# A change to a kernel

A Trainium2 kernel in raw Bass. Each change is traced through the code before it is run; then its result is given, and at the end why.

## The inputs

From the reference program:

~~~python
D_MODEL = 1024
BATCH = 1
SEQ = 1024
DEPTH = 2
DEC_BATCH = 8
DEC_SEQ = 4
PAST_LEN = 1024
PAGE_SIZE = 128
N_MIXERS = 2
N_CONV_LAYERS = (DEPTH + 1) // 2
N_ATTN_LAYERS = DEPTH // 2
CONV_WIDTH = 31
CONV_HIST = CONV_WIDTH - 1
N_HEADS = 16
HEAD_DIM = D_MODEL // N_HEADS
Q_BLOCK = 128
D_FF = ((8 * D_MODEL + 3 * 256 - 1) // (3 * 256)) * 256
EPS = 1e-6
FORGET_BIAS_MEAN = 3.0
kernel_name = "conformer_conv_fox_hybrid_step"
_drawn_inputs = setup_inputs
def setup_inputs(seed: int = 0) -> dict:
    key = jax.random.key(seed)
    ks = jax.random.split(key, 24)
    D, H, F, K = D_MODEL, N_HEADS, D_FF, CONV_WIDTH
    NC, NA = N_CONV_LAYERS, N_ATTN_LAYERS
    n_pages = PAST_LEN // PAGE_SIZE
    n_used = DEC_BATCH * n_pages
    n_phys = n_used + max(1, n_used // 4)
    nrm = jax.random.normal
    f32 = jnp.float32
    page_table = jax.random.permutation(ks[0], n_phys)[:n_used].reshape(DEC_BATCH, n_pages).astype(jnp.int32)
    return {
        "x_prompt": nrm(ks[1], (BATCH, SEQ, D), f32),
        "x_sample": nrm(ks[2], (DEC_BATCH, DEC_SEQ, D), f32),
        "state_conv": 0.5 * nrm(ks[3], (NC, DEC_BATCH, CONV_HIST, D), f32),
        "cache_k": nrm(ks[4], (NA, n_phys, PAGE_SIZE, H, HEAD_DIM), f32),
        "cache_v": nrm(ks[5], (NA, n_phys, PAGE_SIZE, H, HEAD_DIM), f32),
        "cache_logf": jax.nn.log_sigmoid(FORGET_BIAS_MEAN + nrm(ks[6], (NA, n_phys, PAGE_SIZE, H), f32)),
        "page_table": page_table,
        "norm_mix_g": 1.0 + 0.02 * nrm(ks[7], (DEPTH, D), f32),
        "norm_ffn_g": 1.0 + 0.02 * nrm(ks[8], (DEPTH, D), f32),
        "norm_final_g": 1.0 + 0.02 * nrm(ks[9], (D,), f32),
        "conv_w_in": nrm(ks[10], (NC, D, 2 * D), f32) * D ** -0.5,
        "conv_b_in": 0.02 * nrm(ks[11], (NC, 2 * D), f32),
        "conv_w_dw": nrm(ks[12], (NC, K, D), f32) * K ** -0.5,
        "conv_b_dw": 0.02 * nrm(ks[13], (NC, D), f32),
        "conv_ln_g": 1.0 + 0.02 * nrm(ks[14], (NC, D), f32),
        "conv_ln_b": 0.02 * nrm(ks[15], (NC, D), f32),
        "conv_w_out": nrm(ks[16], (NC, D, D), f32) * D ** -0.5,
        "conv_b_out": 0.02 * nrm(ks[17], (NC, D), f32),
        "attn_w_in": nrm(ks[18], (NA, D, 3 * D + H), f32) * D ** -0.5,
        "attn_b_f": FORGET_BIAS_MEAN + nrm(ks[19], (NA, H), f32),
        "attn_w_out": nrm(ks[20], (NA, D, D), f32) * D ** -0.5,
        "ffn_w_gu": nrm(ks[21], (DEPTH, D, 2 * F), f32) * D ** -0.5,
        "ffn_w_down": nrm(ks[22], (DEPTH, F, D), f32) * F ** -0.5,
    }
def setup_inputs(seed=0):
    import zlib
    import numpy as np
    out = dict(_drawn_inputs(seed))
    spreads = {}
    factors = {'norm_ffn_g': 3.063,
     'norm_final_g': 8.007,
     'conv_b_in': 2.744,
     'conv_ln_g': 3.696,
     'conv_ln_b': 3.955,
     'cache_logf': 7.917,
     'conv_b_out': 4.556}
    for name, (base, spread) in spreads.items():
        noise = np.random.default_rng([zlib.crc32(name.encode()), seed]).standard_normal(out[name].shape)
        drawn = base * np.exp(spread * noise) if base else spread * noise
        out[name] = __import__('jax').numpy.asarray(drawn.astype(out[name].dtype))
    for name, factor in factors.items():
        out[name] = (out[name] * factor).astype(out[name].dtype)
    return out
~~~

## The kernel

This version passes the check below. Parts that the changes do not touch are left out, as marked.

~~~python
from contextlib import ExitStack
import concourse.bass as bass
from concourse import mybir
F32 = mybir.dt.float32
FR = mybir.dt.float32r
I32 = mybir.dt.int32
ALU = mybir.AluOpType
ACT = mybir.ActivationFunctionType
AX = mybir.AxisListType
ds = bass.ds
P = 128
NEG = -1.0e30
def hybrid_step(nc, x_prompt, x_sample, state_conv, cache_k, cache_v, cache_logf, page_table,
# ... lines 14 to 18 left out
    D = x_prompt.shape[2]
    SEQ = x_prompt.shape[1]
    NREQ, TNEW = x_sample.shape[0], x_sample.shape[1]
    NS = NREQ * TNEW
    T = SEQ + NS
    C = D // P
    NB = 3
    BW = T // NB
    NT = SEQ // P
    F = ffn_w_down.shape[1]
    FC = F // P
    KW = conv_w_dw.shape[1]
    HIST = KW - 1
    H = cache_k.shape[3]
# ... lines 33 to 44 left out
    R_MIX, R_FFN, R_FIN, R_BIN, R_BDW, R_LNG, R_LNB, R_BOUT, R_DW = 0, 2, 4, 5, 7, 8, 9, 10, 11
    NPAR = R_DW + KW
    with ExitStack() as ctx:
        def sem(name):
            return ctx.enter_context(nc.semaphore(name))
        where = {}
        def at(name, shape, dt, offset):
            size = 4
            for n in shape[1:]:
                size *= n
            assert offset % 32 == 0 and offset + size <= 229376, (name, offset, size)
            where[name] = (offset, size)
            return nc.alloc_sbuf_tensor_at(name, shape, dt, offset=offset)
        def after(name, pad=32):
            o, s = where[name]
            return (o + s + pad - 1) // pad * pad
# ... lines 61 to 67 left out
        zero = at("zero", [P, 1], F32, after("epst"))
        X = at("X", [P, C, T], F32, after("zero"))
        ssq = at("ssq", [P, NB, BW], F32, after("X"))
        rs = at("rs", [P, NB, BW], F32, after("ssq"))
        sq = at("sq", [P, NB, BW], F32, after("rs"))
        tm = at("tm", [P, 3, BW], F32, after("sq"))
# ... lines 74 to 76 left out
        xhi = at("xhi", [P, C, T], FR, after("wlo"))
        xlo = at("xlo", [P, C, T], FR, after("xhi"))
# ... lines 79 to 81 left out
        H0 = where["hhi"][0]
        ht = at("ht", [P, NB, BW], F32, after("hlo"))
        xin = at("xin", [P, NT, D], F32, H0)
        xsin = at("xsin", [NS, D], F32, after("xin"))
        hin = at("hin", [NREQ * HIST // 2, 2, D], F32, after("xsin"))
        prow = at("prow", [NPAR, D], F32, where["xlo"][0])
        ycv = at("ycv", [P, C, T], F32, H0)
        u = at("u", [P, ULEN], F32, after("ycv"))
# ... lines 90 to 101 stand in the diff
        stg = at("stg", [P, 2, T], F32, after("Vt"))
        ktok = at("ktok", [P, 2, NT, P], F32, after("stg"))
        kns = at("kns", [NS, D], F32, where["tm"][0])
        newqk = at("newqk", [P, 3 * C, NS], F32, after("ktok"))
        own = at("own", [P, C, H], F32, after("newqk"))
# ... lines 107 to 121 stand in the diff
        den = at("den", [P, 16], F32, after("nmx"))
        rden = at("rden", [P, 16], F32, after("den"))
# ... lines 124 to 130 stand in the diff
        ka = at("ka", [DH + 1, 2, SEQ], F32, after("qa"))
        pr = at("pr", [P, 2, SEQ], F32, after("ka"))
        pt = at("pt", [P, 2, SEQ], F32, after("pr"))
        on = at("on", [P, NT, P], F32, where["tm"][0])
        OT = at("OT", [P, C, T], F32, where["xlo"][0])
        PAST = NPG * P
        kr = at("kr", [P, 4, D], F32, where["stg"][0])
        assert after("kr") <= where["newqk"][0]
# ... lines 139 to 156 left out
        k_scr = nc.dram_tensor("k_scr", (D, SEQ), F32).ap()
        c_scr = nc.dram_tensor("c_scr", (H, SEQ), F32).ap()
        cb_scr = nc.dram_tensor("cb_scr", (NREQ * H, NPG * P), F32).ap()
        PS = ctx.enter_context(nc.psum_tensor("PS", [P, 8, 512], F32))
        s_const = sem("s_const")
# ... lines 162 to 170 left out
        mm = sem("mm")
        ev = [sem("ev0"), sem("ev1")]
# ... lines 173 to 178 left out
        n_sqrt = sem("n_sqrt")
        n_rec = sem("n_rec")
        n_tm = sem("n_tm")
        n_hi = sem("n_hi")
        n_lo = sem("n_lo")
        l_mm = sem("l_mm")
        l_d = sem("l_d")
# ... lines 186 to 191 stand in the diff
        st_out = sem("st_out")
        h_hi = sem("h_hi")
        out_st = sem("out_st")
        out_st2 = sem("out_st2")
        f_ld = sem("f_ld")
        f_hi = sem("f_hi")
        f_lo = sem("f_lo")
        f_mm = sem("f_mm")
        f_z = sem("f_z")
        f_e = sem("f_e")
        nqk = sem("nqk")
        stg_st = [sem("stg_st0"), sem("stg_st1")]
        kt_tr = sem("kt_tr")
# ... lines 205 to 263 left out
        PAIRS_FFN = sum(GROUPS) + len(GROUPS) * PAIRS_OUT
        Q_CONV_IN = 0
        Q_CONV_OUT = Q_CONV_IN + C
        Q_FFN0 = Q_CONV_OUT + PAIRS_OUT
        Q_ATTN_IN = Q_FFN0 + PAIRS_FFN
        Q_ATTN_OUT = Q_ATTN_IN + 3 * C // 2
        Q_FFN1 = Q_ATTN_OUT + PAIRS_OUT
        Q_END = Q_FFN1 + PAIRS_FFN
        EV = [Q_CONV_IN, Q_CONV_OUT]
# ... lines 273 to 279 stand in the diff
            return q * NB + (b + 1 - NB * EV[s])
        def past(eng, s, value):
            if not isinstance(value, int) or value > 0:
                eng.wait_ge(s, value)
        QK, QV = Q_ATTN_IN + C // 2, Q_ATTN_IN + C
        NTAU = 2 * NT
# ... lines 286 to 288 left out
        def tok(t):
            return slice(t * P, (t + 1) * P) if t < NT else slice(LAST, T)
# ... lines 291 to 295 left out
        def _(sp):
# ... lines 297 to 301 left out
            def load_unit(s, w, row0, kc, col):
                src = w[row0:row0 + kc * P, ds(col, P)].rearrange("(k p) f -> p k f", p=P)
                dst = wraw[:, s, 0:kc * P].rearrange("p (k f) -> p k f", f=P)
                sp.dma_start(dst, src).then_inc(w_ld[s], 16)
# ... lines 306 to 343 left out
            sp.dma_start(wfr[:, :, :], attn_w_in[0][:, 3 * D:3 * D + H].rearrange("(k p) h -> p k h", p=P)
                         ).then_inc(f_ld, 16)
            sp.dma_start(bf[:, :], attn_b_f.broadcast_to([P, H])).then_inc(f_ld, 16)
            sp.dma_start(ptab[:, :], page_table.rearrange("(a b) n -> a (b n)", a=1)).then_inc(f_ld, 16)
            load_pairs(Q_ATTN_IN + 2, 2, attn_w_in[0], 0, C,
                       lambda i: (i * (2 * P) + 4 * P, i * (2 * P) + 5 * P))
            sp.wait_ge(f_ld, 48)
# ... lines 351 to 356 stand in the diff
                    load_unit(s, attn_w_in[0], 0, C, i * (2 * P) + (D + s * P))
                for j in range(NPG):
                    v = page(i * NPG + j)
                    sp.dma_start(lc[:, j, ds(i, 1), :], cache_logf[0][ds(v, 1)].rearrange("a p h -> p a h")
                                 ).then_inc(lc_ld, 16)
            load_pairs(Q_ATTN_OUT, 2, attn_w_out[0], 0, C, two)
            sp.wait_ge(mm, Q_ATTN_OUT * 2 * NB)
            for s in range(2):
                sp.wait_ge(stg_st[s], 16 * C)
            sp.wait_ge(c_st, 16)
            def load_head(i, s):
                h = i * 2 + s
                sp.dma_start(qa[0:DH, s, :], q_scr[ds(h * DH, DH), :]).then_inc(a_ld[s], 16)
                sp.dma_start(ka[0:DH, s, :], k_scr[ds(h * DH, DH), :]).then_inc(a_ld[s], 16)
                sp.dma_start(ka[DH:DH + 1, s, :], c_scr[ds(h, 1), :]).then_inc(a_ld[s], 16)
# ... lines 372 to 426 left out
        def _(pool):
            nc.gpsimd.memset(ident[:, :], 0.0).then_inc(s_const, 1)
            nc.gpsimd.memset(ones[:, :], 1.0).then_inc(s_const, 1)
            nc.gpsimd.memset(epst[:, :], EPS).then_inc(s_const, 1)
            nc.gpsimd.memset(cmask[:, :], 0.0).then_inc(s_const, 1)
            pool.wait_ge(s_const, 4)
            nc.gpsimd.affine_select(out=ident[:, :], in_=ident[:, :], compare_op=ALU.not_equal, fill=1.0,
                                    base=0, pattern=[[-1, P]], channel_multiplier=1).then_inc(s_const, 1)
            nc.gpsimd.affine_select(out=upper[:, :], in_=ones[:, :], compare_op=ALU.is_ge, fill=0.0,
                                    base=0, pattern=[[1, P]], channel_multiplier=-1).then_inc(s_const, 1)
            nc.gpsimd.affine_select(out=below[:, :], in_=ones[:, :], compare_op=ALU.is_gt, fill=0.0,
                                    base=0, pattern=[[-1, P]], channel_multiplier=1).then_inc(s_const, 1)
            nc.gpsimd.affine_select(out=cmask[:, :], in_=cmask[:, :], compare_op=ALU.is_ge, fill=NEG,
                                    base=0, pattern=[[-1, P]], channel_multiplier=1).then_inc(s_const, 1)
            nc.gpsimd.affine_select(out=m01[:, :, :], in_=ones[0:NS, 0:NS].rearrange("p (b t) -> p b t", t=TNEW),
                                    compare_op=ALU.is_ge, fill=0.0, base=0, pattern=[[-TNEW, NREQ], [0, TNEW]],
                                    channel_multiplier=1).then_inc(s_const, 1)
            pool.wait_ge(s_const, 9)
            nc.gpsimd.affine_select(out=m01[:, :, :], in_=m01[:, :, :],
                                    compare_op=ALU.is_ge, fill=0.0, base=0, pattern=[[TNEW, NREQ], [1, TNEW]],
# ... lines 447 to 472 stand in the diff
                for j in range(NPG):
                    pool.wait_ge(v_hi, b * NPG + (j + 1))
                    past(pool, v_mm, b * NPG + (j - 1))
                    pool.nop(nofuse=True)
                    nc.gpsimd.tensor_tensor(Vl[:, j % 2, :], vr[:, j % 2, :], Vh[:, j % 2, :].bitcast(F32),
                                            ALU.subtract).then_inc(v_lo, 1)
            value_lows(0)
            with pool.Fori(1, NREQ) as b:
# ... lines 481 to 484 left out
        def _(pe):
            def unit(q, s, kc, hi, lo, before=None, conv=False):
                pe.wait_ge(w_lo, q * 2 + (s + 1))
                for b in range(NB):
                    if conv:
                        if not isinstance(q, int) or q > 0:
                            pe.wait_ge(ev[0], seen(0, q - 1, b))
                    elif not isinstance(q, int) or q > EV[s]:
                        pe.wait_ge(ev[s], seen(s, q - 1, b))
                    out = PS[:, NB * s + b, 0:BW]
                    for k in range(kc):
                        if before:
                            before(b, k)
                        wh, wl = whi[:, s, k * P:(k + 1) * P], wlo[:, s, k * P:(k + 1) * P]
                        nc.tensor.matmul(out, wh, hi[:, k, blk(b)], start=(k == 0), stop=False)
                        nc.tensor.matmul(out, wl, hi[:, k, blk(b)], start=False, stop=False)
                        m = nc.tensor.matmul(out, wh, lo[:, k, blk(b)], start=False, stop=(k == kc - 1))
                    m.then_inc(mm, 1)
# ... lines 503 to 513 left out
            def norm_sums(r):
                for b in range(NB):
                    pe.wait_ge(s_ssq, PIECES * (r + 1) - (NB - 1 - b))
                    if b == 2:
                        pe.wait_ge(n_sqrt, NORM_OF_RMS[r] * NB + 1)
# ... lines 519 to 524 left out
            def ffn(q, n_norm):
                for gi, g in enumerate(GROUPS):
                    pairs(q, g, C, xhi, xlo, normed(n_norm) if gi == 0 else None)
                    q += g
                    def hidden(b, k, last=g - 1, done=q - 1):
                        if b == 0 and k == 0:
                            pe.wait_ge(ev[0], seen(0, done - 1, NB - 1))
                        if k == last:
                            pe.wait_ge(ev[0], seen(0, done, b))
                    pairs(q, PAIRS_OUT, g, hhi, hlo, hidden)
                    q += PAIRS_OUT
            pe.wait_ge(s_const, 8)
# ... lines 537 to 560 left out
            pe.wait_ge(n_sqrt, NB)
# ... lines 562 to 574 left out
            pe.wait_ge(c_done, C)
# ... lines 576 to 584 left out
            for b in range(NB):
                for c in range(C):
                    pe.wait_ge(l_sq, b * C + c + 1)
                    nc.tensor.matmul(PS[:, 3 + b, 0:BW], ones[:, :], sq[:, tmi(b, c), :],
                                     start=(c == 0), stop=(c == C - 1)).then_inc(l_mm, 1)
            pe.wait_ge(l_d, PIECES)
            pe.wait_ge(n_sqrt, 2 * NB)
            pairs(Q_CONV_OUT, PAIRS_OUT, C, xhi, xlo, normed(1))
            norm_sums(1)
# ... lines 594 to 607 stand in the diff
                m = (q - QK) * 2 + s
                for half in range(2):
                    past(pe, kt_ev, m * 2 + (half - 1))
                    for j in range(4):
# ... lines 612 to 620 stand in the diff
                keys_tr(q - 1, 1)
                unit(q, 1, C, xhi, xlo)
                keys_tr(q, 0)
            keys_tr(QV - 1, 1)
            def new_tr(u0, done):
                pe.wait_ge(nqk, u0 + C)
                for half in range(2):
                    pe.wait_ge(kt_ev, done + half - 1)
                    for j in range(4):
                        m = nc.tensor.transpose(PS[0:NS, 6 + half, j * P:(j + 1) * P],
# ... lines 631 to 637 stand in the diff
                for j in range(i):
                    nc.tensor.matmul(PS[:, 6, i * H:(i + 1) * H], ones[:, :], Lf[:, j, :], start=False,
                                     stop=(j == i - 1))
            nc.tensor.matmul(PS[0:NS, 6, NT * H:(NT + 1) * H], m01[:, :, :].rearrange("p b t -> p (b t)"),
                             Lnew[:, :], start=True, stop=True).then_inc(c_mm, 1)
            unit(QV, 0, C, xhi, xlo)
# ... lines 644 to 668 left out
            for s in range(2):
                pe.wait_ge(ev[s], seen(s, Q_ATTN_OUT - 1, NB - 1))
# ... lines 671 to 676 left out
            def probs_tr(base, t):
                pe.wait_ge(a_exp, base + (t + 1))
# ... lines 679 to 683 left out
            def values(i, base, t):
                pe.wait_ge(a_pt, base + (t + 1))
# ... lines 686 to 704 left out
            def prompt_pair(i):
                base = i * NTAU
# ... lines 707 to 729 left out
            prompt_pair(0)
            with pe.Fori(1, C) as i:
                prompt_pair(i)
            probs_tr((C - 1) * NTAU, NTAU - 1)
            values(C - 1, (C - 1) * NTAU, NTAU - 2)
            outputs_tr(C - 1, 0)
# ... lines 736 to 742 stand in the diff
                past(pe, k_lo, n - 1)
                if j == 1:
                    past(pe, d_s, b * 4)
                if j == 3:
                    past(pe, p_lo, b * 2)
                for c in range(C):
# ... lines 749 to 836 left out
        def _(act):
            def hi_part(q, s):
                act.wait_ge(w_ld[s], q * 16 + 16)
                nc.scalar.activation(whi[:, s, :], wraw[:, s, :], ACT.Copy).then_inc(w_hi, 1)
            def next_hi(q, s):
                act.wait_ge(mm, q * (2 * NB) + (NB * s + NB))
                hi_part(q + 1, s)
            def norm_hi(n, b):
                for c in range(C):
                    act.wait_ge(n_tm, (n * NB + b) * C + c + 1)
                    nc.scalar.activation(xhi[:, c, blk(b)], tm[:, tmi(b, c), :], ACT.Copy).then_inc(n_hi, 1)
            def rms_apply(r):
                n = NORM_OF_RMS[r]
                for b in range(NB):
                    act.wait_ge(n_mm, r * NB + b + 1)
                    nc.scalar.activation(rs[:, b, :], PS[:, 6 + b % 2, 0:BW], ACT.Sqrt,
                                         bias=epst[:, 0:1], scale=1.0 / D).then_inc(n_sqrt, 1)
                    norm_hi(n, b)
            def residual(q0, n, r, more=True):
                def pair(q, prep):
                    for s in range(2):
                        for b in range(NB if r is not None else 0):
                            act.wait_ge(ev[s], seen(s, q, b))
# ... lines 860 to 871 left out
            def ffn(q, r, more=True):
                for gi, g in enumerate(GROUPS):
                    with act.Fori(q, q + g) as i:
                        for b in range(NB):
                            act.wait_ge(mm, i * (2 * NB) + (b + 1))
                            act.wait_ge(ev[0], seen(0, i - 1, b))
                            nc.scalar.activation(ht[:, b, :], PS[:, b, 0:BW], ACT.Silu).then_inc(gate, 1)
                        next_hi(i, 0)
                        for b in range(NB):
                            act.wait_ge(ev[1], seen(1, i, b))
                            act.nop(nofuse=True)
                            nc.scalar.activation(hhi[:, ds(i - q, 1), blk(b)].rearrange("p a t -> p (a t)"),
                                                 ht[:, b, :], ACT.Copy).then_inc(h_hi, 1)
# ... lines 885 to 890 left out
            for t in range(NT + 1):
                act.wait_ge(s_xin[1], t + 1)
                n = P if t < NT else NS
                nc.scalar.activation(X[:, 4:8, t * P:t * P + n],
                                     PS[:, 3 + t % 3, 0:4 * n].rearrange("p (c t) -> p c t", t=n),
                                     ACT.Copy).then_inc(s_xev[1], 1)
            for c in range(C):
                for b in range(NB):
# ... lines 899 to 903 left out
                    nc.scalar.activation(sq[:, b, :], X[:, c, blk(b)], ACT.Square).then_inc(s_sq, 1)
# ... lines 905 to 907 left out
            def glu(q):
                next_hi(q, 0)
                for b in range(NB):
                    act.wait_ge(mm, q * (2 * NB) + (NB + b + 1))
                    if not isinstance(q, int) or q > 0:
                        act.wait_ge(ev[0], seen(0, q - 1, b))
                    act.nop(nofuse=True)
                    nc.scalar.activation(ht[:, b, :], PS[:, NB + b, 0:BW], ACT.Sigmoid,
                                         bias=par[:, ds(q, 1), R_BIN + 1:R_BIN + 2].rearrange("p a b -> p (a b)")
                                         ).then_inc(gate, 1)
                next_hi(q, 1)
            glu(0)
            with act.Fori(1, C) as q:
                glu(q)
            act.wait_ge(st_tr, 1)
            nc.scalar.activation(ustate[:, 4 * P:8 * P], PS[0:HIST + NS, 7, :], ACT.Copy).then_inc(st_ev, 1)
            act.wait_ge(st_ev, 2)
            act.dma_start(conv_state_prompt[0, 0], ustate[0:HIST, :]).then_inc(st_out, 16)
            act.dma_start(conv_state_sample[0][:, HIST - TNEW:HIST, :],
                          ustate[HIST:HIST + NS, :]).then_inc(st_out, 16)
            act.dma_start(conv_state_sample[0][:, 0:HIST - TNEW, :],
                          state_conv[0][:, TNEW:HIST, :]).then_inc(out_st2, 16)
            for b in range(NB):
                for c in range(C):
# ... lines 932 to 935 left out
                    nc.scalar.activation(sq[:, tmi(b, c), :], ycv[:, c, blk(b)], ACT.Square).then_inc(l_sq, 1)
            for b in range(NB):
                act.wait_ge(l_mm, NB + (b + 1) * C)
                nc.scalar.activation(rs[:, b, :], PS[:, 3 + b, 0:BW], ACT.Sqrt,
                                     bias=epst[:, 0:1], scale=1.0 / D).then_inc(n_sqrt, 1)
            for b in range(NB):
                for c in range(C):
# ... lines 943 to 947 left out
                    nc.scalar.activation(xhi[:, c, blk(b)], tm[:, tmi(b, c), :], ACT.Copy).then_inc(n_hi, 1)
# ... lines 949 to 952 left out
            def store_staged(q, s, scr, q0):
                act.wait_ge(ev[s], seen(s, q, NB - 1))
                act.nop(nofuse=True)
                act.dma_start(scr[ds(q * (2 * P) + (s * P - q0 * 2 * P), P), :], stg[:, s, 0:SEQ]
                              ).then_inc(stg_st[s], 16)
            with act.Fori(Q_ATTN_IN, QK) as q:
                for s in range(2):
# ... lines 960 to 971 stand in the diff
                m = (q - QK) * 2 + s
                past(act, kt_st[s], (q - QK) * 16)
                for half in range(2):
                    act.wait_ge(kt_tr, m * 2 + (half + 1))
                    nc.scalar.activation(ktok[:, s, 4 * half:4 * half + 4, :],
                                         PS[:, 6 + half, :].rearrange("p (t f) -> p t f", f=P), ACT.Copy
                                         ).then_inc(kt_ev, 1)
                act.wait_ge(kt_ev, m * 2 + 2)
# ... lines 980 to 987 stand in the diff
            def keys_pair(q):
                next_hi(q, 0)
                keys_out(q - 1, 1)
                store_staged(q, 0, k_scr, QK)
                next_hi(q, 1)
                keys_out(q, 0)
                store_staged(q, 1, k_scr, QK)
            keys_pair(QK + 1)
# ... lines 996 to 1006 left out
            def values_out(q, s):
                m = (q - QK) * 2 + s
                for half in range(2):
                    act.wait_ge(kt_tr, m * 2 + (half + 1))
# ... lines 1011 to 1017 left out
            act.dma_start(c_scr, negct[:, :]).then_inc(c_st, 16)
# ... lines 1019 to 1031 left out
            def probs_out(base, t):
                act.wait_ge(a_tr, base + (t + 1))
                past(act, a_pv, base + (t - 1))
                nk = (t % NT + 1) * P
                nc.scalar.activation(pt[:, t % 2, 0:nk], banks(4, nk), ACT.Copy).then_inc(a_pt, 1)
            def prompt_pair(i):
                base = i * NTAU
                for t in range(NTAU):
# ... lines 1040 to 1044 left out
                    act.wait_ge(a_max, base + (t + 1))
# ... lines 1046 to 1060 left out
            def value_hi(b, j):
                act.wait_ge(v_ld[j % 2], b * (8 * NPG) + (16 * (j // 2) + 16))
                past(act, v_mm, b * NPG + (j - 1))
                nc.scalar.activation(Vh[:, j % 2, :], vr[:, j % 2, :], ACT.Copy).then_inc(v_hi, 1)
# ... lines 1065 to 1112 left out
        def _(dve):
# ... lines 1114 to 1138 left out
            def residual(q0, n, r, bias=False):
                if r is not None:
                    clear_sums(r)
                with dve.Fori(q0, q0 + n) as q:
                    for s in range(2):
                        for b in range(NB):
                            dve.wait_ge(mm, q * (2 * NB) + (s * NB + b + 1))
                            xs = X[:, ds(q * 2 + (s - 2 * q0), 1), blk(b)].rearrange("p a t -> p (a t)")
                            if bias:
                                bc = par[:, ds(q * 2 + (s - 2 * q0), 1), R_BOUT:R_BOUT + 1].rearrange("p a t -> p (a t)")
                                nc.vector.scalar_tensor_tensor(xs, PS[:, NB * s + b, 0:BW], bc, xs,
                                                               ALU.add, ALU.add).then_inc(ev[s], 1)
                            else:
                                nc.vector.tensor_tensor(xs, PS[:, NB * s + b, 0:BW], xs, ALU.add).then_inc(ev[s], 1)
# ... lines 1153 to 1156 left out
            def ffn(q, r, gated):
                for gi, g in enumerate(GROUPS):
                    with dve.Fori(q, q + g) as i:
                        for b in range(NB):
                            dve.wait_ge(gate, i * NB + ((gated - q) * NB + b + 1))
                            dve.wait_ge(mm, i * (2 * NB) + (NB + b + 1))
                            nc.vector.tensor_tensor(ht[:, b, :], PS[:, NB + b, 0:BW], ht[:, b, :], ALU.mult
                                                    ).then_inc(ev[1], 1)
                        for b in range(NB):
                            dve.wait_ge(h_hi, i * NB + ((gated - C - q) * NB + b + 1))
                            hx = (slice(None), ds(i - q, 1), blk(b))
                            nc.vector.tensor_tensor(hlo[hx].rearrange("p a t -> p (a t)"), ht[:, b, :],
                                                    hhi[hx].rearrange("p a t -> p (a t)").bitcast(F32),
                                                    ALU.subtract).then_inc(ev[0], 1)
# ... lines 1171 to 1174 left out
            nc.vector.memset(ssq[:, :, :], 0.0).then_inc(s_zero, 1)
# ... lines 1176 to 1200 left out
            with dve.Fori(0, C) as c:
                n = [0]
                def step(ins):
                    n[0] += 1
                    ins.then_inc(cv, 1)
                def stepped(m):
                    dve.wait_ge(cv, c * KCH + (m + 1))
# ... lines 1208 to 1211 left out
                for b in range(NB):
                    dve.wait_ge(gate, c * NB + (b + 1))
                    lo, hi = b * BW, min((b + 1) * BW, SEQ)
                    ins = nc.vector.scalar_tensor_tensor(
                        u[:, HIST + lo:HIST + hi], PS[:, b, 0:hi - lo], wc[:, R_BIN:R_BIN + 1], ht[:, b, 0:hi - lo],
                        ALU.add, ALU.mult)
                    if b == NB - 1:
                        step(ins)
                        ins = nc.vector.scalar_tensor_tensor(
                            us[:, :, HIST:HSEG], PS[:, b, hi - lo:BW].rearrange("p (b t) -> p b t", t=TNEW),
                            wc[:, R_BIN:R_BIN + 1], ht[:, b, hi - lo:BW].rearrange("p (b t) -> p b t", t=TNEW),
                            ALU.add, ALU.mult)
                    ins.then_inc(ev[0], 1)
                dve.wait_ge(ev[0], c * NB + NB)
                step(nc.vector.tensor_copy(utail[:, ds(c, 1), 0:HIST].rearrange("p a t -> p (a t)"),
                                           u[:, SEQ:SEQ + HIST]))
                step(nc.vector.tensor_copy(utail[:, ds(c, 1), HIST:HIST + NS].rearrange(
# ... lines 1229 to 1235 stand in the diff
                        step(nc.vector.tensor_tensor(
                            up[:, :, t, :], us[:, :, t:t + KW],
                            wc[:, R_DW:R_DW + KW].rearrange("p (a k) -> p a k", a=1).broadcast_to([P, NREQ, KW]),
                            ALU.mult))
                    if k == TNEW + 2:
                        step(nc.vector.tensor_reduce(ys[:, :], uprod[:, :, :], AX.X, ALU.add))
                    if k == TNEW + 4:
                        step(nc.vector.tensor_scalar(
# ... lines 1244 to 1256 stand in the diff
            nc.vector.tensor_copy(ustate[:, 0:4 * P], PS[0:HIST + NS, 6, :]).then_inc(st_ev, 1)
            for b in range(NB):
                dve.wait_ge(l_mm, b + 1)
                for c in range(C):
                    nc.vector.scalar_tensor_tensor(ycv[:, c, blk(b)], PS[:, b, 0:BW], -1.0 / D, ycv[:, c, blk(b)],
                                                   ALU.mult, ALU.add).then_inc(l_d, 1)
            dve.wait_ge(st_out, 32)
            def centred(b, c):
                return nc.vector.tensor_tensor(tm[:, tmi(b, c), :], ycv[:, c, blk(b)], rs[:, b, :], ALU.mult)
            for b in range(NB):
                norm_block(1, b, centred)
            residual(Q_CONV_OUT, PAIRS_OUT, 1, bias=True)
# ... lines 1269 to 1310 stand in the diff
            nc.vector.tensor_scalar(negc[:, :, :], PS[:, 6, 0:NT * H].rearrange("p (t h) -> p t h", h=H),
                                    -1.0, None, ALU.mult).then_inc(c_neg, 1)
            nc.vector.tensor_tensor(
                NM[:, :, :, :],
                madd[:, :, :].rearrange("p b (a t) -> p b a t", a=1).broadcast_to([NS, NREQ, H, TNEW]),
                PS[0:NS, 6, NT * H:(NT + 1) * H].rearrange("p (a h b) -> p a h b", a=1, b=1).broadcast_to(
                    [NS, NREQ, H, TNEW]), ALU.subtract).then_inc(c_neg, 1)
# ... lines 1318 to 1332 left out
            def output(i, base, t, first):
                dve.wait_ge(a_pv, base + (t + 1))
                nc.vector.reciprocal(rden[:, t:t + 1], den[:, t:t + 1]).then_inc(a_rec, 1)
                dve.wait_ge(a_rec, base + (t + 1))
# ... lines 1337 to 1339 left out
                nc.vector.tensor_scalar(on[:, qt, s * DH:(s + 1) * DH], PS[:, 6 + t % 2, 0:DH],
                                        rden[:, t:t + 1], None, ALU.mult).then_inc(a_on, 1)
# ... lines 1342 to 1345 left out
            def prompt_pair(i):
                base = i * NTAU
                first = isinstance(i, int)
                for t in range(NTAU):
                    qt = t % NT
                    dve.wait_ge(a_sc, base + (t + 1))
                    diag = banks(2 * (t % 2), (qt + 1) * P)[:, qt * P:(qt + 1) * P]
                    nc.vector.tensor_tensor(diag, diag, cmask[:, :], ALU.add).then_inc(a_mk, 1)
                    dve.wait_ge(a_mk, base + (t + 1))
# ... lines 1355 to 1369 left out
            def queries(b):
# ... lines 1371 to 1378 left out
                nc.vector.tensor_tensor(qs[:, :, 64:P], qx[:, :, :, :].rearrange("p c h t -> p c (h t)"),
                                        qs[:, :, 0:64].bitcast(F32), ALU.subtract).then_inc(d_q, 1)
            def key_lo(b, j):
# ... lines 1382 to 1384 left out
                nc.vector.tensor_tensor(KTl[part], banks(2 * (j % 2), D).rearrange("p (c f) -> p c f", f=P),
                                        KTh[part].bitcast(F32), ALU.subtract).then_inc(k_lo, 1)
            def probs_lo(b):
                dve.wait_ge(p_hi, b + 1)
                nc.vector.tensor_tensor(PTs[:, :, 64:P], PS[:, 2, :].rearrange("p (k c) -> p k c", c=64),
                                        PTs[:, :, 0:64].bitcast(F32), ALU.subtract).then_inc(p_lo, 1)
# ... lines 1391 to 1489 left out
~~~

## The check

Each version is built for the chip and then run in the instruction-level simulator with its race detector on. The run must end, and the outputs must be finite and agree with the reference within bounds. A version can fail by a data race, a semaphore race, a deadlock, NaN or inf, wrong values, a read of memory that it has not written, or a refusal by the build. The simulator fills memory that was never written with NaN and refuses most reads of bytes that still belong to an earlier tile.

## Change 1, to the kernel above

~~~diff
--- before.py
+++ after.py
@@ -90,12 +90,14 @@
         uprod = at("uprod", [P, NREQ * TNEW, KW], F32, after("u"))
         yacc = at("yacc", [P, SEQ], F32, after("uprod"))
         ys = at("ys", [P, NS], F32, after("yacc"))
+        yp = at("yp", [P, SEQ], F32, where["tm"][0])
         assert after("ys") <= where["ht"][0]
         hist = at("hist", [P, C, NREQ * HIST], F32, after("ht"))
         wc = at("wc", [P, NPAR], F32, after("hist"))
         utail = at("utail", [P, C, HIST + NS], F32, after("wc"))
         ustate = at("ustate", [HIST + NS, D], F32, where["xlo"][0])
         m01 = at("m01", [NS, NREQ, TNEW], F32, after("utail"))
+        isumh = at("isumh", [2 * H, H], F32, where["m01"][0] + 256)
         madd = at("madd", [NS, NREQ, TNEW], F32, after("m01"))
         Vt = at("Vt", [P, NT, D], F32, H0)
         vnew = at("vnew", [NS, D], F32, where["ssq"][0])
@@ -107,15 +109,15 @@
         isum = at("isum", [P, 64], F32, after("own"))
         NMT = at("NMT", [H * TNEW, NREQ, NS], F32, after("isum"))
         wfr = at("wfr", [P, C, H], F32, after("NMT"))
-        wfh = at("wfh", [P, C, H], FR, after("wfr"))
-        wfl = at("wfl", [P, C, H], FR, after("wfh"))
-        bf = at("bf", [P, H], F32, after("wfl"))
+        bf = at("bf", [P, H], F32, after("wfr"))
+        wfs = at("wfs", [P, C, P], FR, where["sq"][0])
+        zf = at("zf", [2 * H, T], F32, where["tm"][0])
         fz = at("fz", [P, NT + 1, H], F32, after("bf"))
         fe = at("fe", [P, NT + 1, H], F32, after("fz"))
         Lf = at("Lf", [P, NT + 1, H], F32, after("fe"))
         Lnew = at("Lnew", [NS, H], F32, after("Lf"))
-        negc = at("negc", [P, NT, H], F32, where["wfh"][0])
-        negct = at("negct", [H, SEQ], F32, after("Lnew"))
+        negc = at("negc", [P, NT, H], F32, after("Lnew"))
+        negct = at("negct", [H, SEQ], F32, after("negc"))
         NM = at("NM", [NS, NREQ, H, TNEW], F32, after("negct"))
         ptab = at("ptab", [1, NREQ * NPG], I32, after("NM"))
         nmx = at("nmx", [P, 16], F32, where["wfr"][0])
@@ -124,7 +126,7 @@
         smx = at("smx", [H * TNEW, 1], F32, after("rden"))
         sden = at("sden", [H * TNEW, 1], F32, after("smx"))
         srd = at("srd", [P, 1], F32, after("sden"))
-        assert after("srd") <= where["wfh"][0] and after("ptab") <= where["m01"][0]
+        assert after("srd") <= where["bf"][0] and after("ptab") <= where["m01"][0]
         lc = at("lc", [P, NPG, NREQ, H], F32, where["sq"][0])
         cbT = at("cbT", [NREQ * H, NPG * P], F32, where["rs"][0])
         qa = at("qa", [DH + 1, 2, SEQ], F32, where["xhi"][0])
@@ -186,6 +188,7 @@
         l_sq = sem("l_sq")
         l_silu = sem("l_silu")
         cv = sem("cv")
+        p_tap = sem("p_tap")
         c_done = sem("c_done")
         st_tr = sem("st_tr")
         st_ev = sem("st_ev")
@@ -273,7 +276,9 @@
         PIECES = NB * C
         NORM_OF_RMS = [0, 2, 3, 4, 5]
         HR = NREQ * HIST // 2
-        KCH = KW + TNEW + 6
+        KP = 12
+        KD = KW - KP
+        KCH = KD + TNEW + 7
         def blk(b):
             return slice(b * BW, (b + 1) * BW)
         def seen(s, q, b):
@@ -351,6 +356,7 @@
             def page(n):
                 sp.nop(nofuse=True)
                 return sp.value_load(ptab[0:1, ds(n, 1)], min_val=0, max_val=NPHYS - 1)
+            sp.wait_ge(f_mm, NB)
             with sp.Fori(0, C) as i:
                 for s in range(2):
                     sp.wait_ge(w_lo, i * 2 + (2 * QK + s - 1))
@@ -447,26 +453,43 @@
                                     channel_multiplier=-1).then_inc(s_const, 1)
             pool.wait_ge(s_const, 10)
             nc.gpsimd.tensor_scalar(madd[:, :, :], m01[:, :, :], -NEG, NEG, ALU.mult, ALU.add).then_inc(s_const, 1)
+            nc.gpsimd.memset(isumh[:, :], 0.0).then_inc(s_const, 1)
+            for s in range(2):
+                pool.wait_ge(s_const, 12 + s)
+                nc.gpsimd.affine_select(out=isumh[:, :], in_=isumh[:, :], compare_op=ALU.not_equal, fill=1.0,
+                                        base=-H * s, pattern=[[-1, H]], channel_multiplier=1).then_inc(s_const, 1)
+            pool.wait_ge(s_const, 14)
             def low_parts(q):
                 for s in range(2):
                     pool.wait_ge(w_hi, q * 2 + (s + 1))
                     nc.gpsimd.tensor_tensor(wlo[:, s, :], wraw[:, s, :], whi[:, s, :].bitcast(F32),
                                             ALU.subtract).then_inc(w_lo, 1)
-            with pool.Fori(0, QK) as q:
+            nc.gpsimd.memset(zero[:, :], 0.0).then_inc(p_tap, 1)
+            low_parts(0)
+            with pool.Fori(0, C) as c:
+                low_parts(c + 1)
+                pool.wait_ge(ev[0], c * NB + NB)
+                for k in range(KD, KW):
+                    pool.wait_ge(p_tap, c * KP + (k - KD + 1))
+                    acc = yp[:, :] if k > KD else zero[:, 0:1].broadcast_to([P, SEQ])
+                    pool.nop(nofuse=True)
+                    nc.gpsimd.scalar_tensor_tensor(yp[:, :], u[:, k:k + SEQ], wc[:, R_DW + k:R_DW + k + 1], acc,
+                                                   ALU.mult, ALU.add).then_inc(p_tap, 1)
+            with pool.Fori(C + 1, QK) as q:
                 low_parts(q)
             pool.wait_ge(nqk, 1)
             nc.gpsimd.memset(own[:, :, :], 0.0).then_inc(s_const, 1)
             nc.gpsimd.memset(isum[:, :], 0.0).then_inc(s_const, 1)
             for s in range(2):
-                pool.wait_ge(s_const, 13 + 2 * s)
+                pool.wait_ge(s_const, 16 + 2 * s)
                 nc.gpsimd.affine_select(out=own[64 * s:64 * s + 64, :, :], in_=own[64 * s:64 * s + 64, :, :],
                                         compare_op=ALU.not_equal, fill=1.0, base=-s, pattern=[[-2, C], [1, H]],
                                         channel_multiplier=0).then_inc(s_const, 1)
-                pool.wait_ge(s_const, 14 + 2 * s)
+                pool.wait_ge(s_const, 17 + 2 * s)
                 nc.gpsimd.affine_select(out=isum[64 * s:64 * s + 64, :], in_=isum[64 * s:64 * s + 64, :],
                                         compare_op=ALU.not_equal, fill=1.0, base=0, pattern=[[-1, 64]],
                                         channel_multiplier=1).then_inc(s_const, 1)
-            pool.wait_ge(s_const, 17)
+            pool.wait_ge(s_const, 20)
             with pool.Fori(QK, Q_ATTN_OUT + 1) as q:
                 low_parts(q)
             def value_lows(b):
@@ -594,14 +617,18 @@
             ffn(Q_FFN0, 2)
             norm_sums(2)
             pairs(Q_ATTN_IN, C // 2, C, xhi, xlo, normed(3))
-            pe.wait_ge(n_sqrt, 4 * NB)
-            pe.wait_ge(f_lo, 1)
+            pe.wait_ge(f_lo, 2)
+            for b in range(NB):
+                pe.wait_ge(ev[1], seen(1, QK - 1, b))
+                for k in range(C):
+                    nc.tensor.matmul(PS[:, 3 + b, 0:BW], wfs[:, k, :], xhi[:, k, blk(b)], start=(k == 0), stop=False)
+                    m = nc.tensor.matmul(PS[:, 3 + b, 0:BW], wfs[:, k, :], xlo[:, k, blk(b)],
+                                         start=False, stop=(k == C - 1))
+                m.then_inc(f_mm, 1)
+            unit(QK, 0, C, xhi, xlo)
+            pe.wait_ge(f_z, NB)
             for t in range(NT + 1):
-                out = PS[:, 6, t * H:(t + 1) * H]
-                for k in range(C):
-                    nc.tensor.matmul(out, xhi[:, k, tok(t)], wfh[:, k, :], start=(k == 0), stop=False)
-                    nc.tensor.matmul(out, xlo[:, k, tok(t)], wfh[:, k, :], start=False, stop=False)
-                    m = nc.tensor.matmul(out, xhi[:, k, tok(t)], wfl[:, k, :], start=False, stop=(k == C - 1))
+                m = nc.tensor.matmul(PS[:, 6, t * H:(t + 1) * H], zf[:, tok(t)], isumh[:, :], start=True, stop=True)
             m.then_inc(f_mm, 1)
             def keys_tr(q, s):
                 pe.wait_ge(ev[s], seen(s, q, NB - 1))
@@ -612,9 +639,8 @@
                         tr = nc.tensor.transpose(PS[:, 6 + half, j * P:(j + 1) * P],
                                                  stg[:, s, tok(4 * half + j)], ident[:, :])
                     tr.then_inc(kt_tr, 1)
-            unit(QK, 0, C, xhi, xlo)
             unit(QK, 1, C, xhi, xlo)
-            pe.wait_ge(f_z, 1)
+            pe.wait_ge(f_z, NB + 1)
             keys_tr(QK, 0)
             with pe.Fori(QK + 1, QV) as q:
                 unit(q, 0, C, xhi, xlo)
@@ -631,7 +657,7 @@
                                                 newqk[:, u0 + 4 * half + j, :], ident[:, :])
                     m.then_inc(kn_tr, 1)
             new_tr(C, 2 * C)
-            pe.wait_ge(f_z, 4)
+            pe.wait_ge(f_z, NB + 4)
             pe.wait_ge(kn_ev, 1)
             for i in range(NT):
                 nc.tensor.matmul(PS[:, 6, i * H:(i + 1) * H], upper[:, :], Lf[:, i, :], start=True, stop=(i == 0))
@@ -736,7 +762,7 @@
             values(C - 1, (C - 1) * NTAU, NTAU - 1)
             outputs_tr(C - 1, 1)
             pe.wait_ge(o_ev, 2 * C)
-            pe.wait_ge(s_const, 17)
+            pe.wait_ge(s_const, 20)
             def page_tr(b, j):
                 n = b * NPG + j
                 pe.wait_ge(k_ld[j % 4], b * 32 + (16 * (j // 4) + 16))
@@ -960,12 +986,14 @@
                     next_hi(q, s)
                     store_staged(q, s, q_scr, Q_ATTN_IN)
             act.wait_ge(f_ld, 48)
-            nc.scalar.activation(wfh[:, :, :], wfr[:, :, :], ACT.Copy).then_inc(f_hi, 1)
-            act.wait_ge(f_z, 2)
+            nc.scalar.activation(wfs[:, :, 0:H], wfr[:, :, :], ACT.Copy).then_inc(f_hi, 1)
+            next_hi(QK, 0)
+            store_staged(QK, 0, k_scr, QK)
+            act.wait_ge(f_z, NB + 2)
             nc.scalar.activation(fe[:, :, :], fe[:, :, :], ACT.Exp).then_inc(f_e, 1)
             act.wait_ge(f_e, 1)
             nc.scalar.activation(fe[:, :, :], fe[:, :, :], ACT.Ln, bias=ones[:, 0:1]).then_inc(f_e, 1)
-            act.wait_ge(f_z, 4)
+            act.wait_ge(f_z, NB + 4)
             act.dma_start(logf_prompt[0, 0].rearrange("(t p) h -> p t h", p=P), Lf[:, 0:NT, :]).then_inc(out_st, 16)
             act.dma_start(logf_sample[0].rearrange("b t h -> (b t) h"), Lnew[:, :]).then_inc(out_st, 16)
             def keys_out(q, s):
@@ -980,8 +1008,6 @@
                 act.nop(nofuse=True)
                 act.dma_start(k_prompt[0, 0].rearrange("(t p) h d -> p t (h d)", p=P)[:, :, ds(m * P, P)],
                               ktok[:, s, :, :]).then_inc(kt_st[s], 16)
-            next_hi(QK, 0)
-            store_staged(QK, 0, k_scr, QK)
             next_hi(QK, 1)
             keys_out(QK, 0)
             store_staged(QK, 1, k_scr, QK)
@@ -1229,7 +1255,7 @@
                     "p a (b t) -> p (a b) t", t=TNEW), us[:, :, HIST:HSEG]))
                 step(nc.vector.tensor_scalar(yacc[:, :], u[:, 0:SEQ], wc[:, R_DW:R_DW + 1],
                                              wc[:, R_BDW:R_BDW + 1], ALU.mult, ALU.add))
-                for k in range(1, KW):
+                for k in range(1, KD):
                     have = n[0]
                     if k <= TNEW:
                         t = k - 1
@@ -1244,13 +1270,12 @@
                             ycv[:, ds(c, 1), SEQ:T].rearrange("p a t -> p (a t)"), ys[:, :],
                             wc[:, R_BDW:R_BDW + 1], None, ALU.add))
                     stepped(have)
-                    dst = yacc[:, :] if k < KW - 1 else ycv[:, ds(c, 1), 0:SEQ].rearrange("p a t -> p (a t)")
-                    ins = nc.vector.scalar_tensor_tensor(dst, u[:, k:k + SEQ], wc[:, R_DW + k:R_DW + k + 1],
-                                                         yacc[:, :], ALU.mult, ALU.add)
-                    if k < KW - 1:
-                        step(ins)
-                    else:
-                        ins.then_inc(c_done, 1)
+                    step(nc.vector.scalar_tensor_tensor(yacc[:, :], u[:, k:k + SEQ], wc[:, R_DW + k:R_DW + k + 1],
+                                                        yacc[:, :], ALU.mult, ALU.add))
+                stepped(n[0])
+                dve.wait_ge(p_tap, c * KP + (KP + 1))
+                nc.vector.tensor_tensor(ycv[:, ds(c, 1), 0:SEQ].rearrange("p a t -> p (a t)"), yacc[:, :], yp[:, :],
+                                        ALU.add).then_inc(c_done, 1)
                 assert n[0] == KCH, n
                 dve.wait_ge(c_done, c + 1)
             dve.wait_ge(st_tr, 1)
@@ -1269,42 +1294,49 @@
             rms_apply(1, R_FFN)
             ffn(Q_FFN0, 2, C)
             rms_apply(2, R_MIX + 1)
+            def qk_half(q, s, scale, keys, values):
+                u = (q - Q_ATTN_IN) * 2 + s
+                if values:
+                    dve.wait_ge(stg_st[s], 16 * C)
+                else:
+                    past(dve, stg_st[s], (q - Q_ATTN_IN) * 16)
+                if keys:
+                    past(dve, kt_tr, ((q - QK) * 2 + (s - 1)) * 2)
+                for b in range(NB):
+                    dve.wait_ge(mm, q * (2 * NB) + (s * NB + b + 1))
+                    if b == NB - 1:
+                        nc.vector.tensor_scalar(
+                            newqk[:, ds(u, 1), :].rearrange("p a t -> p (a t)"),
+                            PS[:, NB * s + b, BW - NS:BW], scale, None, ALU.mult).then_inc(nqk, 1)
+                    nc.vector.tensor_scalar(stg[:, s, blk(b)], PS[:, NB * s + b, 0:BW], scale, None,
+                                            ALU.mult).then_inc(ev[s], 1)
             def qk_pair(q, scale, keys, values=False):
                 for s in range(2):
-                    u = (q - Q_ATTN_IN) * 2 + s
-                    if values:
-                        dve.wait_ge(stg_st[s], 16 * C)
-                    else:
-                        past(dve, stg_st[s], (q - Q_ATTN_IN) * 16)
-                    if keys:
-                        past(dve, kt_tr, ((q - QK) * 2 + (s - 1)) * 2)
-                    for b in range(NB):
-                        dve.wait_ge(mm, q * (2 * NB) + (s * NB + b + 1))
-                        if b == NB - 1:
-                            nc.vector.tensor_scalar(
-                                newqk[:, ds(u, 1), :].rearrange("p a t -> p (a t)"),
-                                PS[:, NB * s + b, BW - NS:BW], scale, None, ALU.mult).then_inc(nqk, 1)
-                        nc.vector.tensor_scalar(stg[:, s, blk(b)], PS[:, NB * s + b, 0:BW], scale, None,
-                                                ALU.mult).then_inc(ev[s], 1)
+                    qk_half(q, s, scale, keys, values)
             qk_pair(Q_ATTN_IN, SCALE, False)
             with dve.Fori(Q_ATTN_IN + 1, QK) as q:
                 qk_pair(q, SCALE, False)
+            nc.vector.memset(wfs[:, :, 2 * H:P], 0.0).then_inc(f_lo, 1)
             dve.wait_ge(f_hi, 1)
-            nc.vector.tensor_tensor(wfl[:, :, :], wfr[:, :, :], wfh[:, :, :].bitcast(F32), ALU.subtract
+            nc.vector.tensor_tensor(wfs[:, :, H:2 * H], wfr[:, :, :], wfs[:, :, 0:H].bitcast(F32), ALU.subtract
                                     ).then_inc(f_lo, 1)
-            dve.wait_ge(f_mm, 1)
+            for b in range(NB):
+                dve.wait_ge(f_mm, b + 1)
+                nc.vector.tensor_copy(zf[:, blk(b)], PS[0:2 * H, 3 + b, 0:BW]).then_inc(f_z, 1)
+            qk_half(QK, 0, 1.0, False, False)
+            dve.wait_ge(f_mm, NB + 1)
             nc.vector.tensor_tensor(fz[:, :, :], PS[:, 6, 0:(NT + 1) * H].rearrange("p (t h) -> p t h", h=H),
                                     bf[:, :].rearrange("p (a h) -> p a h", a=1).broadcast_to([P, NT + 1, H]),
                                     ALU.add).then_inc(f_z, 1)
-            dve.wait_ge(f_z, 1)
+            dve.wait_ge(f_z, NB + 1)
             nc.vector.scalar_tensor_tensor(fe[:, :, :], fz[:, :, :], -1.0, fz[:, :, :], ALU.mult, ALU.min
                                            ).then_inc(f_z, 1)
             dve.wait_ge(f_e, 2)
             nc.vector.scalar_tensor_tensor(Lf[:, :, :], fz[:, :, :], 0.0, fe[:, :, :], ALU.min, ALU.subtract
                                            ).then_inc(f_z, 1)
-            dve.wait_ge(f_z, 3)
+            dve.wait_ge(f_z, NB + 3)
             nc.vector.tensor_copy(Lnew[:, :], Lf[P - NS:P, NT, :]).then_inc(f_z, 1)
-            qk_pair(QK, 1.0, False)
+            qk_half(QK, 1, 1.0, False, False)
             with dve.Fori(QK + 1, QV) as q:
                 qk_pair(q, 1.0, True)
             dve.wait_ge(c_mm, 1)
~~~

### Trace

1. The diff, in order.
   - Buffers: `yp` and `zf` lie on `tm`. `isumh` sits 256 bytes past `m01`. `wfs` lies on `sq` and replaces `wfh`/`wfl`. `bf`, `negc` and `negct` move.
   - New semaphore `p_tap`; `KP = 12`, `KD = 19`, `KCH = KD + TNEW + 7`.
   - SP: `sp.wait_ge(f_mm, NB)` before the loop that loads weights and `lc`.
   - Pool: builds `isumh`, clears `zero`, runs 12 taps per channel chunk into `yp`; `s_const` targets rise by 3.
   - PE: forget-gate product goes through `wfs` into banks 3 to 5, then `zf` with `isumh` into bank 6; `unit(QK, 0)` moves between them; `f_z` targets rise.
   - ACT: copies into `wfs[:, :, 0:H]`; `next_hi(QK, 0)` and its store move ahead of the softplus.
   - DVE: 18 loop taps plus a final add with `yp`; `qk_pair` is split into halves; it builds the rest of `wfs`, copies `zf`, and shifts `f_z` counts.

2. Sizes: T = 1024 + 32 = 1056, BW = 352, C = 8. `yp` takes 4096 bytes of `tm`'s 3·352·4 = 4224. `wfs` takes 8·128·4 = 4096 of `sq`'s 4224, and `zf` takes 4224 of 4224. `m01` and `madd` are 128 bytes each, so `isumh` starts where `madd` ends. Its end goes 64 bytes past the old end of `madd`. The offsets of the first constants are left out, so no total can be formed.

3. Does DVE's `assert n[0] == KCH` still hold? The old version had 39 printed steps against a constant of 31+4+6 = 41, so the omitted lines hold 2. Now there are 4 before the loop, 4 + 1 + 1 for the sample part, 18 taps and the same 2: 30. KCH = 19+4+7 = 30. The assertion holds.

4. Do the Pool taps stay ordered? The clear of `zero` gives `p_tap` = 1. At c = 0 the waits run 1 to 12 and leave 13, which DVE awaits with `c * KP + (KP + 1)`. At c = 3 they run 37 to 48 and leave 49, and DVE waits for 49. At c = 7 the final value is 97, matching 84+13. DVE rewrites `u` only in the next trip, after that wait. Pool rewrites `yp` only after `ev[0]` of the next chunk, which DVE raises after `c_done`. Old `tm` readers finish before PE's unit 0 completes, hence before `ev[0]` reaches 3. No race appears among these.

5. Can Pool's order stall the convolution? `low_parts(c + 1)` needs `w_hi` of unit c+1, hence `mm` of unit c. That needs `ev[0]` of unit c-1 and Pool's taps through c-2 at the most, all already issued. The units covered are 0, then 1 to 8, then 9 to QK-1: each once. No cycle here.

6. `s_const`: 11 before, `isumh` clear 12, two selects 13 and 14 with waits 12 and 13. The clears of `own` and `isum` give 15 and 16, the four selects 17 to 20, and the waits 16, 17, 18, 19 and 20 match. PE reads `isumh` after `w_lo` values that Pool raises after its wait for 14, so that read is ordered.

7. `sp.wait_ge(f_mm, NB)` protects `wfs` from the `lc` loads, since both lie on `sq`. What else stands behind it on SP? The loop body is:
   `sp.wait_ge(w_lo, i * 2 + (2 * QK + s - 1))`
   `load_unit(s, attn_w_in[0], 0, C, i * (2 * P) + (D + s * P))`.
   At i = 0 the column is D + s·128, the first key columns. A raw slot for unit q is free when `w_lo` reaches 2q + s - 1, and at i = 0 that gives q = QK. The last printed load before it, `load_pairs(Q_ATTN_IN + 2, 2, ...)`, covers Q_ATTN_IN+2 and +3, and QK = Q_ATTN_IN + 4. So unit QK's weights are loaded only after `f_mm` reaches 3.

8. Who needs those weights before `f_mm` reaches 3? ACT's query loop, `with act.Fori(Q_ATTN_IN, QK) as q`, runs `next_hi(q, s)`, which calls `hi_part(q + 1, s)`. That begins with `act.wait_ge(w_ld[s], q * 16 + 16)` for the new q. First trip: unit Q_ATTN_IN+1, loaded. Middle trip: Q_ATTN_IN+2 or +3, loaded. Last trip, q = QK-1, s = 0: `w_ld[0]` must reach QK·16 + 16, which only the load of unit QK supplies. Until then it holds QK·16.

9. Could `f_mm` reach 3 while ACT is stuck there? The first three increments come from PE's new loop, after `pe.wait_ge(f_lo, 2)`. The second increment of `f_lo` is DVE's subtraction into `wfs[:, :, H:2 * H]`, after `dve.wait_ge(f_hi, 1)`. The memset supplies only the first. `f_hi` is raised by ACT's copy into `wfs[:, :, 0:H]`, which stands after the query loop. ACT's own queue is in order, and the stuck wait is earlier in its stream.

10. The chain closes: SP waits for `f_mm` 3, PE for `f_lo` 2, DVE for `f_hi` 1, ACT for `w_ld[0]`, and that load is behind SP's wait. Could earlier `f_mm` increments break it? The old DVE code used `f_mm` 1 as the signal that the forget product was complete, so nothing raises it earlier. The old SP had no such wait, so it loaded QK once `w_lo` allowed, and ACT left its loop.

11. Remaining places. The `f_z` counts are consistent: 1 to 3 from `zf`, 4 from `fz`, 5 from `fe`, 6 from `Lf`, 7 from `Lnew`, against waits NB, NB+1, NB+2, NB+3 and NB+4. The `zf` matmul reads 32 partitions of fp32 data on both sides and writes 16 columns per group in bank 6. Pool touches only SBUF in its taps, so the Trainium skill's ban on GpSimd in PSUM is not met. The Trainium skill does not say whether Pool accepts `scalar_tensor_tensor`. Any omitted users of `zero` are unknown.

12. Weighing: the four-way cycle depends on no timing, because each link is a fixed position in one engine's stream. The convolution part should run through, and both its taps and counts look sound. The forecast is that the run stops at the end of the query projection, with SP, PE, DVE and ACT waiting on each other.

Verdict before the run: it deadlocks (chance of passing: 3 in 100).

### Result

The version was refused by the build.

~~~text
ValueError: I-2025: Engine Pool is invalid for TensorScalarPtr instruction. Must be DVE. A scalar_tensor_tensor runs only on the Vector engine (DVE), and the compiler refuses the program. Use nc.vector.scalar_tensor_tensor
  line 1519, in kernel: hybrid_step(nc, *args)
  line 432, in hybrid_step: @block.gpsimd
  line 476, in _: nc.gpsimd.scalar_tensor_tensor(yp[:, :], u[:, k:k + SEQ], wc[:, R_DW + k:R_DW + k + 1], acc,
~~~

## Trying a fix

The build refuses the Pool tap at line 476: `nc.gpsimd.scalar_tensor_tensor` lowers to TensorScalarPtr, which must run on DVE. The change moved 12 taps to Pool in that form. Pool is to keep them, so each tap can become a broadcast multiply and an add, both `tensor_tensor`, which Pool already runs in `low_parts`. The product needs 4096 bytes that the convolution leaves idle; `sq` has 4224. Writing the first product straight into `yp` makes `zero` unnecessary, so a trip raises `p_tap` 1 + 2 * 11 = 23 times, and DVE's count must follow. Steps 7 to 10 also found a cycle behind this refusal: SP's wait for `f_mm` precedes the load of unit QK. Only the `lc` loads need that wait, so it belongs between the weight loads and them.

~~~diff
--- before.py
+++ after.py
@@ -92,4 +92,5 @@
         ys = at("ys", [P, NS], F32, after("yacc"))
         yp = at("yp", [P, SEQ], F32, where["tm"][0])
+        ytap = at("ytap", [P, SEQ], F32, where["sq"][0])
         assert after("ys") <= where["ht"][0]
         hist = at("hist", [P, C, NREQ * HIST], F32, after("ht"))
@@ -278,4 +279,5 @@
         HR = NREQ * HIST // 2
         KP = 12
+        PTAPS = 2 * KP - 1
         KD = KW - KP
         KCH = KD + TNEW + 7
@@ -357,9 +359,9 @@
                 sp.nop(nofuse=True)
                 return sp.value_load(ptab[0:1, ds(n, 1)], min_val=0, max_val=NPHYS - 1)
-            sp.wait_ge(f_mm, NB)
             with sp.Fori(0, C) as i:
                 for s in range(2):
                     sp.wait_ge(w_lo, i * 2 + (2 * QK + s - 1))
                     load_unit(s, attn_w_in[0], 0, C, i * (2 * P) + (D + s * P))
+                sp.wait_ge(f_mm, NB)
                 for j in range(NPG):
                     v = page(i * NPG + j)
@@ -465,5 +467,4 @@
                     nc.gpsimd.tensor_tensor(wlo[:, s, :], wraw[:, s, :], whi[:, s, :].bitcast(F32),
                                             ALU.subtract).then_inc(w_lo, 1)
-            nc.gpsimd.memset(zero[:, :], 0.0).then_inc(p_tap, 1)
             low_parts(0)
             with pool.Fori(0, C) as c:
@@ -471,9 +472,16 @@
                 pool.wait_ge(ev[0], c * NB + NB)
                 for k in range(KD, KW):
-                    pool.wait_ge(p_tap, c * KP + (k - KD + 1))
-                    acc = yp[:, :] if k > KD else zero[:, 0:1].broadcast_to([P, SEQ])
+                    m = k - KD
+                    if m > 0:
+                        pool.wait_ge(p_tap, c * PTAPS + (2 * m - 1))
+                    prod = ytap if m > 0 else yp
                     pool.nop(nofuse=True)
-                    nc.gpsimd.scalar_tensor_tensor(yp[:, :], u[:, k:k + SEQ], wc[:, R_DW + k:R_DW + k + 1], acc,
-                                                   ALU.mult, ALU.add).then_inc(p_tap, 1)
+                    nc.gpsimd.tensor_tensor(prod[:, :], u[:, k:k + SEQ],
+                                            wc[:, R_DW + k:R_DW + k + 1].broadcast_to([P, SEQ]),
+                                            ALU.mult).then_inc(p_tap, 1)
+                    if m > 0:
+                        pool.wait_ge(p_tap, c * PTAPS + 2 * m)
+                        pool.nop(nofuse=True)
+                        nc.gpsimd.tensor_tensor(yp[:, :], yp[:, :], ytap[:, :], ALU.add).then_inc(p_tap, 1)
             with pool.Fori(C + 1, QK) as q:
                 low_parts(q)
@@ -1274,5 +1282,5 @@
                                                         yacc[:, :], ALU.mult, ALU.add))
                 stepped(n[0])
-                dve.wait_ge(p_tap, c * KP + (KP + 1))
+                dve.wait_ge(p_tap, c * PTAPS + PTAPS)
                 nc.vector.tensor_tensor(ycv[:, ds(c, 1), 0:SEQ].rearrange("p a t -> p (a t)"), yacc[:, :], yp[:, :],
                                         ALU.add).then_inc(c_done, 1)
~~~

Pool is left with `tensor_tensor` in the taps, every step waits for the one before it, and DVE awaits all 23. `ytap` is free until ACT's layer-norm squares, which follow `st_ev` 2. SP now loads unit QK before it waits, so ACT can leave the query loop and raise `f_hi`. Risks are the broadcast of a one-column operand on Pool, the memset of the float32r tile `wfs`, and orderings in left-out lines. A pass is more likely than not. Chance of passing: 68 in 100.

The patched version was refused by the build.

~~~text
AssertionError: memset: ap has dtype dt.float32r, which MEMSET cannot write (the compiler back end fails NEFF generation with NCC_IXCG864, an ISA check); memset a float32 bitcast of the access pattern instead, ap.bitcast(dt.float32), which fills it with the constant's float32 bits (a float32r matmul truncates the low 12 mantissa bits of whatever the tile holds)
  line 1527, in kernel: hybrid_step(nc, *args)
  line 1146, in hybrid_step: @block.vector
  line 1327, in _: nc.vector.memset(wfs[:, :, 2 * H:P], 0.0).then_inc(f_lo, 1)
~~~

### A second try, on top of the first

The first fault is gone: the build now passes the Pool taps and stops at a second one, on DVE, that the refusal had hidden. The message says that MEMSET cannot write `dt.float32r`. Line 1327 clears `wfs[:, :, 2 * H:P]`, and the change declares `wfs` with dtype `FR`, since PE multiplies it with `xhi` and `xlo`. Its first 32 columns per chunk come from an activation and a subtraction, which may write that dtype; only the 96 padding columns are filled by memset. A repair can write the same zero bytes through a float32 view. The bits of 0.0 are all zero, so the truncation named in the message changes nothing. `isumh`, `own` and `isum`, the other new or nearby memset targets, are F32.

~~~diff
--- before.py
+++ after.py
@@ -1325,5 +1325,5 @@
             with dve.Fori(Q_ATTN_IN + 1, QK) as q:
                 qk_pair(q, SCALE, False)
-            nc.vector.memset(wfs[:, :, 2 * H:P], 0.0).then_inc(f_lo, 1)
+            nc.vector.memset(wfs[:, :, 2 * H:P].bitcast(F32), 0.0).then_inc(f_lo, 1)
             dve.wait_ge(f_hi, 1)
             nc.vector.tensor_tensor(wfs[:, :, H:2 * H], wfr[:, :, :], wfs[:, :, 0:H].bitcast(F32), ALU.subtract
~~~

The subtraction three lines further already takes `wfs[:, :, 0:H].bitcast(F32)`, so the same view of the other columns should build, and `f_lo` still reaches 2. The stream then meets the simulator for the first time: the `zf` product over 32 partitions, the `p_tap` counts of 23 per trip, and the moved wait on `f_mm`. All counts close on paper; orderings against left-out lines remain the main risk. Chance of passing: 76 in 100.

The patched version passed the check.

The run confirms both repairs of the build and the `p_tap` count of 23; the patched version was not run on a chip. No run tested the moved `f_mm` wait alone. Pool now issues 23 tap instructions per trip instead of 12. A trip's first product has no `p_tap` wait of its own: from the second trip on, the `ev[0]` count that it awaits is raised only after DVE's wait for the taps of the trip before. "three lines further" is two. That `sq` is idle rests partly on left-out lines.

## Why change 1 failed

Two rules decide, and both come from the build's messages. A `scalar_tensor_tensor` is accepted only on the Vector engine, whatever its operands and waits are. A MEMSET may not write a float32r access pattern; a memset through a float32 view of the same bytes, which the message names, is accepted instead.

Before the change, the printed `scalar_tensor_tensor` instructions were all on `nc.vector`. `wfh` and `wfl` were filled whole by an activation and a subtraction. The padding of `wfs` to 128 columns is what brought in a float32r memset.

On a chip. The build refuses this version, so no program exists and nothing reaches a chip.

The trace in hindsight. Step 11 went wrong. It left open whether Pool accepts `scalar_tensor_tensor` and moved on, leaving the only new kind of Pool instruction untested. The printed Pool code otherwise uses `memset`, `affine_select`, `tensor_tensor` and `tensor_scalar` with immediate scalars. That contrast marked the risk, though it did not prove the refusal. Step 9 counted the increment of the `wfs` memset without asking whether a memset may write `FR`, and the build refused that line next. Step 12 then ranked only events of a run, with the build unsettled. Its "The convolution part should run through" is false, because the refused instruction is the convolution's own Pool tap, and its forecast of a deadlock named an outcome that the build never allowed.

The cycle in steps 7 to 10 follows from the printed lines, but it was not run, since the build stopped first. The patched version does not have it: both `load_unit` calls of a trip stand before `sp.wait_ge(f_mm, NB)`, which still holds back the `lc` loads. The counts in steps 3, 4 and 6 hold on recount for the version traced.

To carry over. When a change moves work to another engine or gives a buffer another dtype, check for each new instruction that the engine accepts that very opcode and output dtype before tracing semaphores; the build refuses a `scalar_tensor_tensor` on `nc.gpsimd` and a memset of a float32r tile.
